# A change to a kernel

A Trainium2 kernel in Tile. Each change is traced through the code before it is run; then its result is given, and at the end why.

## The inputs

From the reference program:

~~~python
D_MODEL = 1024
BATCH = 1
SEQ = 1024
DEPTH = 1
HEAD_DIM = 64
ATTN_WIDTH = D_MODEL // 2
N_ATTN_HEADS = ATTN_WIDTH // HEAD_DIM
N_KV_HEADS = 2
GQA_GROUP = N_ATTN_HEADS // N_KV_HEADS
KV_WIDTH = N_KV_HEADS * HEAD_DIM
N_BRANCH = 3
MLP_WIDTH = D_MODEL - ATTN_WIDTH
MLP_GROUP_DIM = 64
N_MLP_GROUPS = MLP_WIDTH // MLP_GROUP_DIM
MIX_WIDTH = ATTN_WIDTH + MLP_WIDTH
IN_SIZES = (ATTN_WIDTH, KV_WIDTH, KV_WIDTH, KV_WIDTH, KV_WIDTH, KV_WIDTH, KV_WIDTH,
            N_BRANCH * N_ATTN_HEADS, MLP_WIDTH, MLP_WIDTH)
IN_WIDTH = sum(IN_SIZES)
CMP_LEN = 32
CMP_STRIDE = 16
CMP_HIDDEN = 256
SLC_LEN = 64
SLC_TOPK = 16
WINDOW = 512
QBLK = 64
CHUNK = 128
D_FF = -(-8 * D_MODEL // (3 * 256)) * 256
ALPHA = (2.0 * DEPTH) ** 0.25
BETA = (8.0 * DEPTH) ** -0.25
LN_EPS = 1e-5
NEG = -1e30
FORCED_SCORE = 1e6
kernel_name = "hymba_nsa_gmlp_deepnorm_adaln"
_first_inputs = setup_inputs
_narrow_inputs = setup_inputs
~~~

The reference program's inputs, by name, type and shape:

~~~text
x: float32 [1, 1024, 1024]
c: float32 [1, 1024]
w_ada: float32 [1, 1024, 6144]
b_ada: float32 [1, 6144]
w_in: float32 [1, 1024, 2328]
cmp_pos: float32 [1, 2, 32, 64]
cmp_w1: float32 [1, 2, 2048, 256]
cmp_w2: float32 [1, 2, 256, 64]
vn_g: float32 [1, 512]
vn_b: float32 [1, 512]
w_s: float32 [1, 8, 128, 128]
b_s: float32 [1, 8, 128]
out_g: float32 [1, 1024]
w_o: float32 [1, 1024, 1024]
ln1_g: float32 [1, 1024]
ln1_b: float32 [1, 1024]
w1: float32 [1, 1024, 2816]
w3: float32 [1, 1024, 2816]
w2: float32 [1, 2816, 1024]
ln2_g: float32 [1, 1024]
ln2_b: float32 [1, 1024]
~~~

## The kernel

This version passes the check below.

~~~python
from contextlib import ExitStack
import concourse.bass as bass
import concourse.tile as tile
from concourse import mybir
from concourse.masks import make_identity
from concourse._compat import with_exitstack
F32 = mybir.dt.float32
F32R = mybir.dt.float32r
AF = mybir.ActivationFunctionType
ALU = mybir.AluOpType
AX = mybir.AxisListType.X
PSUM = bass.MemoryType.PSUM
MULT, ADD, SUB = ALU.mult, ALU.add, ALU.subtract
S = 1024
D = 1024
NT = 8
NK = 8
NH = 8
FF = 2816
NF = FF // 128
ALPHA = 2.0 ** 0.25
EPS = 1e-5
BIG = 4.0e32
SLOPE = [2.0 ** -(h + 1) for h in range(NH)]
OFF = {"q": 0, "kc": 512, "vc": 640, "ksl": 768, "vsl": 896, "kwn": 1024, "vwn": 1152, "gt": 1280, "u": 1304, "v": 1816}
NOSYNC = mybir.DependencyInfo(mybir.DependencyClass.NoSync, mybir.DependencyReason.DATA)
NB, NR = 41, 4
PMAX, LEAD, TL = 10, 60.0, 2
WO = {(1, 0): 4}
PEVERY, NPT = 1000, 6
GR = ((0, 1), (1, 1), (2, 1), (3, 1), (4, 2), (6, 2))
W1, W2, NBEF, LATE = range(2), range(2, 4), (0, 1, 2), 0
EO, ES = 6, 1
UA, BG, PK, EW = 5, 0, (2, 2, 2, 2, 2, 2, 2, 2), "V"
def f(ap):
    return ap.bitcast(F32)
@with_exitstack
def hymba_kernel(ctx, tc, x, c, w_ada, b_ada, w_in, cmp_pos, cmp_w1, cmp_w2, vn_g, vn_b, w_s, b_s,
                 out_g, w_o, ln1_g, ln1_b, w1, w3, w2, ln2_g, ln2_b, out, dbg=None):
    nc = tc.nc
    x, out = x[0], out[0]
    w_ada, w_in, w_o, w1, w3, w2 = w_ada[0], w_in[0], w_o[0], w1[0], w3[0], w2[0]
    V_, P_, A_ = nc.vector, nc.gpsimd, nc.scalar
    dma = nc.sync.dma_start
    cst = ctx.enter_context(tc.tile_pool(name="cst", bufs=1))
    blk = ctx.enter_context(tc.tile_pool(name="blk", bufs=1))
    sml = ctx.enter_context(tc.tile_pool(name="sml", bufs=2))
    pss = ctx.enter_context(tc.tile_pool(name="pss", bufs=2, space=PSUM))
    psg = ctx.enter_context(tc.tile_pool(name="psg", bufs=4, space=PSUM))
    cnt, lasth, lastp = [0], [], []
    marks = []
    def nm_(p):
        cnt[0] += 1
        return f"{p}{cnt[0]}"
    def B(nm="b", dt=F32):
        return blk.tile([128, 1024], dt, tag="b", name=nm_(nm), bufs=NB)
    def RAW(nm="raw"):
        return blk.tile([128, 1024], F32, tag="raw", name=nm_(nm), bufs=NR)
    def H2(dt=F32, tag="h2"):
        return sml.tile([128, 512], dt, tag=tag, name=nm_(tag), bufs=NPT if tag == "pt" else 4)
    def G(nm="g"):
        return psg.tile([128, 512], F32, tag="g", name=nm_(nm), bufs=3)
    def S2(nm="s"):
        return pss.tile([128, 2, 512], F32, tag="s", name=nm_(nm))
    def order(a, b):
        tc.add_manual_dep(a.ins, b.ins.name, NOSYNC, reason="order")
        return a
    def load(o, i, la=4):
        d = dma(o, i)
        if len(marks) >= la:
            order(d, marks[-la])
        return d
    def mm3(o, lh, rh, start, stop, after=None):
        a = nc.tensor.matmul(o, lh[0], rh[0], start=start, stop=False)
        if after is not None:
            order(a, after)
        nc.tensor.matmul(o, lh[0], rh[1], start=False, stop=False)
        r = nc.tensor.matmul(o, lh[1], rh[0], start=False, stop=stop)
        if stop:
            marks.append(r)
    def rnd(e, o, i):
        if e == "A":
            A_.activation(o, i, AF.Copy)
        elif e == "P":
            P_.tensor_scalar(o, i, 1.0, 0.0, MULT, ADD)
        else:
            V_.tensor_copy(o, i)
    def sub(o, i, h):
        return V_.tensor_tensor(o, i, f(h), SUB)
    def g64(ap):
        return ap.rearrange("p (g d) -> p g d", d=64)
    def bc64(ap, n):
        return ap.unsqueeze(2).to_broadcast([128, n, 64])
    ident = cst.tile([128, 128], F32, name="ident")
    make_identity(nc, ident)
    ones = cst.tile([128, 128], F32, name="ones")
    V_.memset(ones, 1.0)
    mhalf = cst.tile([128, 1], F32, name="mhalf")
    V_.memset(mhalf, -0.5)
    def rstd(o, v, n, scale):
        V_.tensor_scalar(o, v, scale, EPS, MULT, ADD)
        lastp[:] = [P_.tensor_tensor(o, o, mhalf.to_broadcast([128, n]), ALU.pow)]
    def trans4(p, src):
        for j in range(4):
            nc.tensor.transpose(out=p[:, j * 128:(j + 1) * 128], in_=src(j), identity=ident)
    seq = [None]
    def dseq(o, i):
        d = dma(o, i)
        if seq[0] is not None:
            order(d, seq[0])
        seq[0] = d
    rows = B("rows")
    dseq(rows[0:8, 0:128], c.rearrange("o (k p) -> (o k) p", p=128))
    pc = G("pc")
    nc.tensor.transpose(out=pc[:, 0:8], in_=rows[0:8, 0:128], identity=ident[0:8, 0:8])
    ccol = cst.tile([128, 8], F32, name="ccol")
    V_.tensor_copy(ccol, pc[:, 0:8])
    cact = cst.tile([128, 8], F32, name="cact")
    A_.activation(cact, ccol, AF.Tanh, scale=0.5)
    V_.scalar_tensor_tensor(cact, cact, 1.0, ccol, ADD, MULT)
    V_.tensor_scalar(cact, cact, 0.5, None, MULT)
    adat, xt = {}, []
    def load_ada(q, n):
        for k4 in range(0, NK, 4 // n):
            t = B("ada")
            tv = t.rearrange("p (k a n) -> p k a n", k=4 // n, a=2)
            for a in range(2):
                dseq(tv[:, :, a, :], w_ada[k4 * 128:(k4 + 4 // n) * 128, a * 1024 + q * 128:a * 1024 + (q + n) * 128]
                     .rearrange("(k p) n -> p k n", p=128))
            for k in range(4 // n):
                adat[q, k4 + k] = t[:, k * 256 * n:(k + 1) * 256 * n]
    def load_x(hf, j):
        xb = B("x")
        dseq(xb.rearrange("p (t n) -> p t n", t=4),
             x[hf * 512:(hf + 1) * 512, j * 256:(j + 1) * 256].rearrange("(t p) n -> p t n", p=128))
        xt.append(xb)
    def split(raw, eh="A", el="V", n=1024):
        h, l = B("wH", F32R)[:, :n], B("wL", F32R)[:, :n]
        rnd(eh, h, raw)
        if el == "P":
            P_.tensor_tensor(l, raw, f(h), SUB)
        else:
            sub(l, raw, h)
        return h, l
    wvr, wkr, wv, wkc = [], [], [], []
    def load_wv(k2):
        wvr.append(B("wvr"))
        dseq(wvr[k2].rearrange("p (k n) -> p k n", k=2),
             w_in[k2 * 256:(k2 + 1) * 256, OFF["v"]:OFF["v"] + 512].rearrange("(k p) n -> p k n", p=128))
    def load_wkc(k2):
        wkr.append(RAW("wkr")[:, 0:512])
        dseq(wkr[k2].rearrange("p (k n) -> p k n", k=2),
             w_in[k2 * 256:(k2 + 1) * 256, OFF["kc"]:OFF["kc"] + 256].rearrange("(k p) n -> p k n", p=128))
    def split_start(q):
        if q % 2 == 0:
            h, l = split(wvr[q // 2], "A", EW)
            for i in range(2):
                wv.append((h[:, i * 512:(i + 1) * 512], l[:, i * 512:(i + 1) * 512]))
            h, l = split(wkr[q // 2], "A", EW, 512)
            for i in range(2):
                wkc.append((h[:, i * 256:(i + 1) * 256], l[:, i * 256:(i + 1) * 256]))
    for q, n in GR:
        load_ada(q, n)
        if q % 2 == 0:
            load_x(0, q // 2)
        if q == 0:
            dseq(rows[0:48, 128:256], b_ada.rearrange("o (k p) -> (o k) p", p=128))
            for i, v in enumerate((ln1_g, ln1_b, out_g)):
                dseq(rows[i * 8:8 + i * 8, 256:384], v.rearrange("o (k p) -> (o k) p", p=128))
            dseq(rows[24:32, 256:384], b_s[0])
            for i in range(2):
                dseq(rows[0:64, 384 + i * 64:448 + i * 64], cmp_pos[0].rearrange("a l d -> (a l) d"))
        if q % 2 == 0:
            load_wv(q // 2)
            load_wkc(q // 2)
    for j in range(4):
        load_x(1, j)
    cols = cst.tile([128, 80], F32, name="cols")
    pc = G("pc")
    nc.tensor.transpose(out=pc[:, 0:48], in_=rows[0:48, 128:256], identity=ident[0:48, 0:48])
    nc.tensor.transpose(out=pc[:, 48:80], in_=rows[0:32, 256:384], identity=ident[0:32, 0:32])
    nc.tensor.transpose(out=pc[:, 80:144], in_=rows[0:64, 384:512], identity=ident[0:64, 0:64])
    posT = cst.tile([128, 64], F32, name="posT")
    V_.tensor_copy(cols, pc[:, 0:80])
    V_.tensor_copy(posT, pc[:, 80:144])
    bcol, l1g, l1b, og, bs = cols[:, 0:48], cols[:, 48:56], cols[:, 56:64], cols[:, 64:72], cols[:, 72:80]
    mod = cst.tile([128, 4, 8], F32, name="mod")
    def ada_fma(acc, w, k, k0=0):
        if k == k0:
            V_.tensor_scalar(acc, w, cact[:, k:k + 1], None, MULT)
        else:
            V_.scalar_tensor_tensor(acc, w, cact[:, k:k + 1], acc, MULT, ADD)
    def ada_cols(acc, m, j0, c0, n):
        r = sml.tile([128, 2, n], F32, name="adr")
        p = [G("pm") for _ in range(n // 2)] or [G("pm")]
        for a in range(2):
            for i in range(n):
                z = a * n + i
                nc.tensor.transpose(out=p[z // 4][:, z % 4 * 128:(z % 4 + 1) * 128], in_=acc[:, a, i * 128:(i + 1) * 128], identity=ident)
        for z, pp in enumerate(p):
            w = min(2 * n, 4)
            V_.tensor_reduce(out=r.rearrange("p a i -> p (a i)")[:, z * 4:z * 4 + w],
                             in_=pp[:, 0:w * 128].rearrange("p (i q) -> p i q", q=128), op=ADD, axis=AX)
        for a in range(2):
            j = j0 + a
            V_.scalar_tensor_tensor(mod[:, m + a, c0:c0 + n], r[:, a, :], float(a), bcol[:, j * 8 + c0:j * 8 + c0 + n], ADD, ADD)
    def affine_split(p, sc, sh, h, l, e="V"):
        t = H2()
        A_.activation(h, p, AF.Identity, scale=sc, bias=sh)
        if e == "V":
            A_.activation(t, p, AF.Identity, scale=sc, bias=sh)
        else:
            V_.tensor_scalar(t, p, sc, sh, MULT, ADD)
        if e == "P":
            lasth[:] = [P_.tensor_tensor(l, t, f(h), SUB)]
        else:
            lasth[:] = [sub(l, t, h)]
    hH = [B("hH", F32R) for _ in range(NK)]
    hL = [B("hL", F32R) for _ in range(NK)]
    def make_t(k, hf):
        p = G("pt")
        trans4(p, lambda j: xt[hf * 4 + k // 2][:, j * 256 + k % 2 * 128:j * 256 + (k % 2 + 1) * 128])
        return p
    def make_h(k, hf, p):
        cs = slice(hf * 512, hf * 512 + 512)
        affine_split(p, mod[:, 1, k:k + 1], mod[:, 0, k:k + 1], hH[k][:, cs], hL[k][:, cs], "P" if hf else "V")
    def OT(nm="ot"):
        return psg.tile([128, 512], F32, tag="ot", name=nm_(nm), bufs=1)
    def start_mm(k, hf, ts=range(4), kc=True):
        for t in ts:
            sl = slice(hf * 512 + t * 128, hf * 512 + (t + 1) * 128)
            mm3(acc4[t // 2][:, t % 2, :], (hH[k][:, sl], hL[k][:, sl]), wv[k], k == 0, k == NK - 1)
        for a in range(2 if kc else 0):
            wk = [w[:, a * 128:(a + 1) * 128] for w in wkc[k]]
            cs = slice(hf * 512, hf * 512 + 512)
            mm3(acck[a], wk, (hH[k][:, cs], hL[k][:, cs]), k == 0, k == NK - 1)
    def split_w_ws(src, views, small=False):
        raw = RAW()
        rv = raw.rearrange("p (k n) -> p k n", k=NK)
        for (s0, n, d0) in views:
            load(rv[:, :, d0:d0 + n], src[:, s0:s0 + n].rearrange("(k p) n -> p k n", p=128))
        if small:
            r = []
            for a in range(2):
                h, l = H2(F32R, "pt"), H2(F32R, "pt")
                rnd("A", h, raw[:, a * 512:(a + 1) * 512])
                sub(l, raw[:, a * 512:(a + 1) * 512], h)
                r += [(h[:, k * 128:(k + 1) * 128], l[:, k * 128:(k + 1) * 128]) for k in range(4)]
            return r
        h, l = split(raw)
        return [(h[:, k * 128:(k + 1) * 128], l[:, k * 128:(k + 1) * 128]) for k in range(NK)]
    def split_w_ts(src, views, n, per, la=4):
        res = []
        for k0 in range(0, NK, per):
            m = min(per, NK - k0)
            raw = RAW()
            for (s0, w, d0) in views:
                load(raw[:, :per * n].rearrange("p (k n) -> p k n", n=n)[:, :m, d0:d0 + w],
                     src[k0 * 128:(k0 + m) * 128, s0:s0 + w].rearrange("(k p) n -> p k n", p=128), la)
            h, l = B("wH", F32R), B("wL", F32R)
            rnd("A", h[:, :m * n], raw[:, :m * n])
            sub(l[:, :m * n], raw[:, :m * n], h[:, :m * n])
            for i in range(m):
                res.append((h[:, i * n:(i + 1) * n], l[:, i * n:(i + 1) * n]))
        return res
    def proj_ts(t, w, o):
        sl = slice(t * 128, (t + 1) * 128)
        for k in range(NK):
            mm3(o, (hH[k][:, sl], hL[k][:, sl]), w[k], k == 0, k == NK - 1)
    def proj_ws(w, hf, o):
        cs = slice(hf * 512, hf * 512 + 512)
        for k in range(NK):
            mm3(o, w[k], (hH[k][:, cs], hL[k][:, cs]), k == 0, k == NK - 1)
    acc4 = [S2("pv0") for i in range(2)]
    acck = [OT("pkc"), G("pvc")]
    prev = []
    for q, n in GR:
        split_start(q)
        aq, ap_ = H2()[:, 0:n * 256], H2()[:, 0:n * 256]
        P_.tensor_scalar(ap_, adat[q, 0], cact[:, 0:1], 0.0, MULT, ADD)
        for k in range(1, PK[q]):
            tp = H2()[:, 0:n * 256]
            P_.tensor_scalar(tp, adat[q, k], cact[:, k:k + 1], 0.0, MULT, ADD)
            P_.tensor_tensor(ap_, ap_, tp, ADD)
        for k in range(PK[q], NK):
            ada_fma(aq, adat[q, k], k, PK[q])
        V_.tensor_tensor(aq, aq, ap_, ADD)
        pt = [make_t(q, 0)]
        w = [(k, r, r == W2) for k in prev for r in (W1, W2)]
        nb = NBEF[len(prev)]
        for k, r, kc in w[:nb]:
            start_mm(k, 0, r, kc)
        ada_cols(aq.rearrange("p (a n) -> p a n", a=2), 0, 0, q, n)
        if n == 2 and not LATE:
            pt.append(make_t(q + 1, 0))
        make_h(q, 0, pt[0])
        m = nb + (len(w) - nb) // 2
        for k, r, kc in w[nb:m]:
            start_mm(k, 0, r, kc)
        if n == 2 and LATE:
            pt.append(make_t(q + 1, 0))
        for k, r, kc in w[m:]:
            start_mm(k, 0, r, kc)
        if n == 2:
            make_h(q + 1, 0, pt[1])
        prev = list(range(q, q + n))
    for k in prev:
        start_mm(k, 0)
    kT = [B("kT") for _ in range(2)]
    vn = [None] * 4
    def v_gelu(t, o):
        if t % 2 == 0:
            vn[t // 2] = B("vn")
        A_.activation(vn[t // 2][:, (t % 2) * 512:(t % 2) * 512 + 512], o, AF.Gelu_apprx_tanh)
    def norm_v(pairs):
        st = [sml.tile([128, 32], F32, name="st") for _ in pairs]
        for i, t2 in enumerate(pairs):
            a = yield
            order(V_.tensor_reduce(out=st[i][:, 0:16], in_=g64(vn[t2]), op=ADD, axis=AX), a)
            V_.tensor_scalar(st[i][:, 0:16], st[i][:, 0:16], 1.0 / 64, None, MULT)
            a = yield
            order(V_.tensor_tensor(g64(vn[t2]), g64(vn[t2]), bc64(st[i][:, 0:16], 16), SUB), a)
        for i, t2 in enumerate(pairs):
            sq = B("sq")
            A_.activation(sq, vn[t2], AF.Square)
            a = yield
            order(V_.tensor_reduce(out=st[i][:, 16:32], in_=g64(sq), op=ADD, axis=AX), a)
            rstd(st[i][:, 16:32], st[i][:, 16:32], 16, 1.0 / 64)
        for i, t2 in enumerate(pairs):
            gv, g2 = vn[t2], vn[t2].rearrange("p (n d) -> p n d", n=2)
            a = yield
            order(V_.tensor_tensor(g64(gv), g64(gv), bc64(st[i][:, 16:32], 16), MULT), a)
            a = yield
            order(V_.tensor_tensor(g2, g2, vng.unsqueeze(1).to_broadcast([128, 2, 512]), MULT), a)
            a = yield
            order(V_.tensor_tensor(g2, g2, vnb.unsqueeze(1).to_broadcast([128, 2, 512]), ADD), a)
    def advance(gen, after, n):
        for _ in range(n):
            try:
                gen.send(after)
            except StopIteration:
                return
    for hf in range(2):
        if hf:
            wu = split_w_ts(w_in, [(OFF["u"], 512, 0)], 512, 2, 5)
            acc4 = [S2("pv0") for i in range(2)]
            acck = [OT("pkc"), G("pvc")]
            pt = make_t(0, 1)
            for k in range(NK):
                make_h(k, 1, pt)
                if k < NK - 1:
                    pt = make_t(k + 1, 1)
                start_mm(k, 1)
        for a in range(2):
            rnd("VA"[a], kT[a][:, hf * 512:hf * 512 + 512], acck[a])
        for t in range(4):
            v_gelu(hf * 4 + t, acc4[t // 2][:, t % 2, :])
        if hf == 0:
            vngb = B("vngb")
            vng, vnb = vngb[:, 0:512], vngb[:, 512:1024]
            dma(vng, vn_g[0:1].to_broadcast([128, 512]))
            dma(vnb, vn_b[0:1].to_broadcast([128, 512]))
    ws_raw = B("ws")
    wsv = ws_raw.rearrange("p (g s) -> p g s", g=8)
    dma(wsv, w_s[0].rearrange("g t s -> t g s"))
    bgs = [[]]
    def bgstep(n=1):
        for _ in range(n):
            for q in bgs:
                if q:
                    q.pop(0)()
    def lazy(nm):
        c_ = []
        def get():
            if not c_:
                c_.append(B(nm))
            return c_[0]
        return get
    def ada_tiles(src, acc, bias=None):
        def one(k):
            t = RAW("ada")
            for a in range(2):
                load(t[:, a * 512:(a + 1) * 512], src(k, a), 3)
            if k == 0 and bias is not None:
                P_.memset(acc(), 0.0)
                load(acc()[0:1], bias, 3)
                V_.scalar_tensor_tensor(acc(), t, cact[:, 0:1], acc(), MULT, ADD)
            else:
                ada_fma(acc(), t, k)
        for k in range(NK):
            bgs[0].append(lambda k=k: one(k))
        for _ in range(3):
            bgs[0].append(lambda: None)
    rowt = {}
    def ada_row(j, nm):
        acc = lazy("acc")
        ada_tiles(lambda k, a: w_ada[k * 128:(k + 1) * 128, j * 1024 + a * 512:j * 1024 + (a + 1) * 512], acc,
                  b_ada[0:1, j * 1024:(j + 1) * 1024])
        def fin():
            o = rowt[nm] = B(nm)
            for hf in range(2):
                p = G("pr")
                nc.tensor.matmul(p, ones, acc()[:, hf * 512:hf * 512 + 512], start=True, stop=True)
                V_.tensor_scalar(o[:, hf * 512:hf * 512 + 512], p, 1.0, None, ADD)
        bgs[0].append(fin)
    ada_row(2, "g1r")
    for hf in range(2):
        acc_ = lazy("acc")
        ada_tiles(lambda k, a, hf=hf: w_ada[k * 128:(k + 1) * 128, (3 + a) * 1024 + hf * 512:(3 + a) * 1024 + (hf + 1) * 512], acc_)
        bgs[0].append(lambda hf=hf, acc_=acc_: ada_cols(acc_().rearrange("p (a n) -> p a n", a=2), 2, 3, hf * 4, 4))
    A2 = cst.tile([128, 8], F32, name="A2")
    B2 = cst.tile([128, 8], F32, name="B2")
    def fin_ab():
        V_.tensor_tensor(A2, l1g, mod[:, 3, :], MULT)
        V_.tensor_tensor(B2, l1b, mod[:, 3, :], MULT)
        V_.tensor_tensor(B2, B2, mod[:, 2, :], ADD)
    bgs[0].append(fin_ab)
    kcH = cst.tile([128, 2, 64], F32R, name="kcH")
    kcL = cst.tile([128, 2, 64], F32R, name="kcL")
    vcm = [cst.tile([128, 128], F32R, name=f"vcm{i}") for i in range(2)]
    cmps = {}
    def cmp_blk(a, q):
        bb = cmps[a, q] = B("blk")
        bv = bb.rearrange("p (l v n) -> p l v n", l=8, v=2)
        V_.memset(bv[:, :, :, 63:64], 0.0)
        for lp in range(2):
            for kv in range(2):
                base = kT[a][kv * 64:kv * 64 + 64, q * 16 + lp:q * 16 + lp + 1]
                iv = bass.AP(tensor=base.tensor, offset=base.offset, ap=[list(base.ap[0]), [2, 8], [16, 63]])
                pv = posT[kv * 64:kv * 64 + 64, a * 32 + q * 16 + lp:a * 32 + q * 16 + lp + 15:2].unsqueeze(2).to_broadcast([64, 8, 63])
                o = bv[lp * 64:lp * 64 + 64, :, kv, 0:63]
                (V_ if kv or lp else P_).tensor_tensor(o, iv, pv, ADD)
    def cmp_mm(a, q, l4):
        if q == 0 and l4 == 0:
            cmps[a] = OT("hid")
        raw = RAW()
        r0 = (q * 8 + l4) * 128
        load(raw.rearrange("p (l n) -> p l n", l=4), cmp_w1[0, a, r0:r0 + 512].rearrange("(l p) n -> p l n", p=128))
        for l in range(4):
            nc.tensor.matmul(cmps[a][:, 0:256], cmps[a, q][:, (l4 + l) * 128:(l4 + l + 1) * 128], raw[:, l * 256:(l + 1) * 256],
                             start=q == 0 and l4 + l == 0, stop=q == 1 and l4 + l == 7)
    def cmp_fin(a):
        cb = B("cb")
        hs, hT = cb[:, 0:256], cb[:, 256:512].rearrange("p (a n) -> p a n", a=2)
        w2a = cb[:, 512:640].rearrange("p (a d) -> p a d", a=2)
        w2d = cb[:, 640:896].rearrange("p (a z d) -> p a z d", a=2, z=2)
        load(w2a, cmp_w2[0, a].rearrange("(i p) d -> p i d", p=128))
        A_.activation(hs, cmps[a][:, 0:256], AF.Gelu_apprx_tanh)
        yield
        p = G("ph")
        for i in range(2):
            nc.tensor.transpose(out=p[:, i * 128:(i + 1) * 128], in_=hs[:, i * 128:(i + 1) * 128], identity=ident)
        V_.tensor_copy(cb[:, 256:512], p[:, 0:256])
        yield
        p = G("pk2")
        if a == 0:
            for i in range(2):
                V_.tensor_copy(w2d[:, :, i, :], w2a)
            for i in range(2):
                nc.tensor.matmul(p[:, 0:128], w2d[:, i].rearrange("p z d -> p (z d)"), hT[:, i, :], start=(i == 0), stop=(i == 1))
            kf = kcH.rearrange("p v n -> p (v n)")
            rnd("A", kf, p[:, 0:128])
            sub(kcL.rearrange("p v n -> p (v n)"), p[:, 0:128], kf)
        else:
            for i in range(2):
                nc.tensor.matmul(p[:, 0:64], hT[:, i, :], w2a[:, i, :], start=(i == 0), stop=(i == 1))
            for kv in range(2):
                src = p[kv * 64:kv * 64 + 64, 0:64]
                for z in range(2):
                    rnd("A", vcm[kv][z * 64:z * 64 + 64, 0:64], src)
                v0 = vcm[kv][kv * 64:kv * 64 + 64]
                for z in range(2):
                    sub(vcm[kv][z * 64:z * 64 + 64, 64:128], src, v0[:, 0:64])
    ym, ymb = [], []
    def proj_u(t):
        if t % 2 == 0:
            yb = B("ym")
            ymb.append(yb)
            ym.extend([yb[:, 0:512], yb[:, 512:1024]])
        o = G("pu")
        proj_ts(t, wu, o)
        A_.activation(ym[t], o, AF.Gelu_apprx_tanh)
    for a in range(2):
        for q in range(2):
            cmp_blk(a, q)
    proj_u(0)
    proj_u(1)
    bgstep(BG)
    P_.affine_select(out=wsv, in_=wsv, pattern=[[0, 8], [-1, 128]], compare_op=ALU.is_ge, fill=0.0, base=0, channel_multiplier=1)
    wsT = B("wsT")
    for a in range(2):
        p = G("pws")
        trans4(p, lambda j: ws_raw[:, (a * 4 + j) * 128:(a * 4 + j + 1) * 128])
        rnd("A", wsT[:, a * 512:a * 512 + 512], p)
    nv = norm_v((0, 1))
    next(nv)
    advance(nv, lasth[0], 12)
    fins = [cmp_fin(a) for a in range(2)]
    for a in range(2):
        for q in range(2):
            for l4 in (0, 4):
                cmp_mm(a, q, l4)
        next(fins[a])
        proj_u(2 + a)
        bgstep(BG)
        next(fins[a])
    proj_u(4)
    bgstep(BG)
    for a in range(2):
        next(fins[a], None)
    def gating(t2):
        vv = vn[t2].rearrange("p (n g d) -> p n g d", n=2, d=64)
        for g in range(0, 8, 4):
            o = G("psv")
            for gg in range(4):
                nc.tensor.matmul(o[:, gg * 128:(gg + 1) * 128], wsT[:, (g + gg) * 128:(g + gg + 1) * 128], vv[:, :, g + gg, :],
                                 start=True, stop=True)
            for gg in range(4):
                yv = ymb[t2].rearrange("p (n g d) -> p n g d", n=2, d=64)[:, :, g + gg, :]
                lasth[:] = [V_.scalar_tensor_tensor(yv, o[:, gg * 128:(gg + 1) * 128].rearrange("p (n d) -> p n d", d=64),
                                        bs[:, g + gg:g + gg + 1], yv, ADD, MULT)]
    wvg = split_w_ts(w_in, [(OFF["vsl"], 128, 0), (OFF["vwn"], 152, 128)], 280, 3)
    for t in range(UA, NT):
        proj_u(t)
        bgstep()
        if t >= 6:
            gating(t - 6)
    def rms(y, n):
        st = sml.tile([128, 16], F32, name="st8")[:, 0:n]
        sq = (H2() if n == 8 else B("sq"))[:, 0:n * 64]
        A_.activation(sq, y, AF.Square)
        V_.tensor_reduce(out=st, in_=g64(sq), op=ADD, axis=AX)
        rstd(st, st, n, 1.0 / 64)
        P_.tensor_tensor(g64(y), g64(y), bc64(st, n), MULT)
    def q_weights(pr):
        return split_w_ws(w_in, [(pr * 64, 64, 0), (pr * 64 + 256, 64, 64)], pr % 2 == 1)
    V = []
    gate = cst.tile([128, 8, 24], F32, name="gate")
    for t in range(NT):
        if t % 2 == 0:
            vb = B("V", F32R)
            V += [vb[:, 0:512], vb[:, 512:1024]]
        if t == 3:
            wks = split_w_ws(w_in, [(OFF["ksl"], 128, 0)])
            wkw = split_w_ws(w_in, [(OFF["kwn"], 128, 0)])
        o = G("pvg")
        proj_ts(t, wvg, o[:, 0:280])
        vv = V[t].rearrange("p (b z d) -> p b z d", b=4, z=2)
        ov = o[:, 0:256].rearrange("p (b d) -> p b d", d=64)
        rnd("A", vv[:, :, 0, :], ov)
        r = sub(vv[:, :, 1, :], ov, vv[:, :, 0, :])
        A_.activation(gate[:, t, :], o[:, 256:280], AF.Tanh, scale=0.5)
        bgstep()
        if t == 0:
            nv = norm_v((2, 3))
            next(nv)
        advance(nv, r, 2)
        if t == 7:
            gating(2)
    gv2 = gate.rearrange("p t g -> p (t g)")
    V_.tensor_scalar(gv2, gv2, 0.5, 0.5, MULT, ADD)
    g0 = gate[:, 0, :].rearrange("p (h b) -> p h b", b=3)[:, :, 0]
    P_.affine_select(out=g0, in_=g0, pattern=[[0, 8]], compare_op=ALU.is_ge, fill=0.0, base=-31, channel_multiplier=1)
    KHb = {(br, hf): B("KH", F32R) for br in range(2) for hf in range(2)}
    KLb = {(br, hf): B("KL", F32R) for br in range(2) for hf in range(2)}
    KH = lambda br, kv, hf: KHb[br, hf][:, kv * 512:(kv + 1) * 512]
    KL = lambda br, kv, hf: KLb[br, hf][:, kv * 512:(kv + 1) * 512]
    for br in range(2):
        if br:
            wq = q_weights(0)
        for hf in range(2):
            o = G("pk")
            proj_ws(wkw if br else wks, hf, o)
            for kv in range(2):
                ps = slice(kv * 64, kv * 64 + 64)
                po = slice(64 - kv * 64, 128 - kv * 64)
                kh = KH(br, kv, hf)
                rnd("A", kh[ps], o[ps])
                sub(KL(br, kv, hf)[ps], o[ps], kh[ps])
                dma(f(kh[po]), f(kh[ps]))
                dma(f(KL(br, kv, hf)[po]), f(KL(br, kv, hf)[ps]))
            bgstep(2)
            if br == 0 and hf == 0:
                gating(3)
            rms(ymb[br * 2 + hf], 16)
    Qb = {(kv, hf, p): B("Q", F32R) for kv in range(2) for hf in range(2) for p in range(2)}
    Q = lambda h, hf: Qb[h // 4, hf, h % 4 // 2][:, (h % 2) * 512:(h % 2) * 512 + 512]
    def q_group(pr, hf):
        o = G("pq")
        proj_ws(wq, hf, o)
        for a in range(2):
            h = pr + 4 * a
            sc = 0.125 / SLOPE[h]
            ps = slice(a * 64, a * 64 + 64)
            po = slice(64 - a * 64, 128 - a * 64)
            qt = Q(h, hf)
            A_.activation(qt[ps], o[ps], AF.Copy, scale=sc)
            V_.scalar_tensor_tensor(qt[po], o[ps], sc, f(qt[ps]), MULT, SUB)
        bgstep(2)
    for pr in range(4):
        wn = q_weights(pr + 1) if pr < 3 else None
        if pr < 3:
            q_group(pr, 0)
        else:
            bgstep(100)
        q_group(pr, 1)
        wq = wn or wq
    distm, dwc = B("distm"), B("dwc")
    distw, distc = dwc[:, 0:640], dwc[:, 640:760]
    order(P_.iota(distm, pattern=[[1, 1024]], base=-896, channel_multiplier=-1, allow_small_or_imprecise_dtypes=True), marks[-2])
    P_.affine_select(out=distm, in_=distm, pattern=[[-1, 1024]], compare_op=ALU.is_ge, fill=-BIG, base=896, channel_multiplier=1)
    P_.affine_select(out=distw, in_=distm[:, 384:1024], pattern=[[1, 640]], compare_op=ALU.is_ge, fill=-BIG, base=-1,
                     channel_multiplier=-1)
    order(P_.iota(distc, pattern=[[16, 120]], base=31 - 896, channel_multiplier=-1, allow_small_or_imprecise_dtypes=True), marks[-2])
    P_.affine_select(out=distc, in_=distc, pattern=[[-16, 120]], compare_op=ALU.is_ge, fill=-BIG, base=896 - 31, channel_multiplier=1)
    def softmax(P, ps, master, slope, nm, den):
        V_.tensor_tensor_reduce(out=P, in0=ps, in1=master, scale=-slope, scalar=3.0e38, op0=ADD, op1=ALU.min, accum_out=nm)
        A_.activation(P, P, AF.Exp, scale=-1.0, bias=nm, accum_out=den)
    ORDER = list(range(NT - 1, -1, -1))
    ATT = ORDER
    units = [(i, kv, br) for i in ATT for kv in range(2) for br in (0, 2, 1)]
    Y = [None] * NT
    ots, stt, PP = {}, {}, {}
    def span(u):
        i, kv, br = u
        if br == 0:
            return 0, 64
        return (0 if br == 1 else max(0, i - 4) * 128), (i + 1) * 128
    def gcol(i, h, br):
        return gate[:, i, h * 3 + br:h * 3 + br + 1]
    def stage_a(u, hh, pre=False):
        i, kv, br = u
        hf = i // 4
        qs = slice((i % 4) * 128, (i % 4) * 128 + 128)
        lo, hi = span(u)
        if hh == 0:
            stt[u] = sml.tile([128, 3, 4], F32, name="ast", bufs=6)
        st = stt[u]
        ps = S2("ps").rearrange("p a n -> p (a n)")
        if br == 0:
            Pc = PP[u, 0] = sml.tile([128, 4, 64], F32, name="Pc", bufs=2)
            for hh in range(4):
                o = ps[:, hh * 256:hh * 256 + 256]
                ql = Q(kv * 4 + hh, hf)[:, qs]
                nc.tensor.matmul(o, ql, kcH[:, kv:kv + 1, :].to_broadcast([128, 4, 64]), start=True, stop=False)
                nc.tensor.matmul(o, ql, kcL[:, kv:kv + 1, :].to_broadcast([128, 4, 64]), start=False, stop=True)
            for hh in range(4):
                softmax(Pc[:, hh, :], ps[:, hh * 256:hh * 256 + 64], distc[:, 56 - 8 * i:120 - 8 * i], SLOPE[kv * 4 + hh],
                        st[:, 0, hh:hh + 1], st[:, 1, hh:hh + 1])
            V_.reciprocal(st[:, 2, :], st[:, 1, :])
            for hh in range(4):
                P_.tensor_scalar(Pc[:, hh, :], Pc[:, hh, :], st[:, 2, hh:hh + 1], gcol(i, kv * 4 + hh, 0), MULT, MULT)
            return
        h = kv * 4 + hh
        W = hi - lo
        cuts = []
        for kf in range(2):
            a, b = max(lo, kf * 512), min(hi, kf * 512 + 512)
            if a >= b:
                continue
            if b - a < 256:
                if a == kf * 512:
                    b = a + 256
                else:
                    a = b - 256
            cuts.append((kf, ps[:, a:b], slice(a - kf * 512, b - kf * 512)))
        for kf, o, ks in cuts:
            nc.tensor.matmul(o, Q(h, hf)[:, qs], KH(br - 1, kv, kf)[:, ks], start=True, stop=False)
        for kf, o, ks in cuts:
            nc.tensor.matmul(o, Q(h, hf)[:, qs], KL(br - 1, kv, kf)[:, ks], start=False, stop=True)
        if i >= 4:
            P = (RAW("P") if pre else B("P"))[:, 0:W]
        else:
            if hh % 2 == 0:
                PP[u, "b"] = B("P")
            P = PP[u, "b"][:, (hh % 2) * 512:(hh % 2) * 512 + W]
        PP[u, hh] = P
        m = distm[:, 1024 - W:1024] if br == 1 else distw[:, 640 - W:640]
        softmax(P, ps[:, lo:hi], m, SLOPE[h], st[:, 0, hh:hh + 1], st[:, 1, hh:hh + 1])
        V_.reciprocal(st[:, 2, hh:hh + 1], st[:, 1, hh:hh + 1])
        P_.tensor_scalar(P, P, st[:, 2, hh:hh + 1], gcol(i, h, br), MULT, MULT)
    nt_ = [0]
    def stage_t(u, j):
        i, kv, br = u
        lo, hi = span(u)
        pt = G("pt")
        ph = H2(F32R, "pt")
        if br == 0:
            for hh in range(4):
                nc.tensor.transpose(out=pt[0:64, hh * 128:(hh + 1) * 128], in_=PP[u, 0][:, hh, :], identity=ident)
            rnd("A", ph[0:64], pt[0:64])
            sub(ph[64:128], pt[0:64], ph[0:64])
            return ph, None
        trans4(pt, lambda hh: PP[u, hh][:, j * 128 - lo:(j + 1) * 128 - lo])
        pl = H2(F32R, "pt")
        nt_[0] += 1
        if nt_[0] % PEVERY == 0:
            t = H2()
            A_.activation(t, pt, AF.Copy)
            rnd("P", ph, t)
            P_.tensor_tensor(pl, t, f(ph), SUB)
        else:
            rnd("A", ph, pt)
            sub(pl, pt, ph)
        return ph, pl
    def stage_v(u, j, hl):
        i, kv, br = u
        if br == 0:
            ots[i, kv] = OT()
            nc.tensor.matmul(ots[i, kv], vcm[kv], hl[0], start=True, stop=False)
            return
        ot = ots[i, kv]
        vs = V[j][:, ((br - 1) * 2 + kv) * 128:((br - 1) * 2 + kv + 1) * 128]
        last = br == 1 and j == i
        nc.tensor.matmul(ot, vs, hl[0], start=False, stop=False)
        r = nc.tensor.matmul(ot, vs, hl[1], start=False, stop=last)
        if last:
            marks.append(r)
            ots[i, kv] = H2()
            A_.activation(ots[i, kv], ot, AF.Copy)
    def stage_e(i, kv):
        po = G("po")
        trans4(po, lambda hh: ots[i, kv][:, hh * 128:(hh + 1) * 128])
        if Y[i] is None:
            yb = B("y")
            Y[i - i % 2], Y[i - i % 2 + 1] = yb[:, 0:512], yb[:, 512:1024]
        V_.tensor_reduce(out=Y[i][:, kv * 256:kv * 256 + 256].rearrange("p (h d) -> p h d", d=64),
                         in_=po.rearrange("p (h z d) -> p h d z", z=2, d=64), op=ADD, axis=AX)
        if kv == 1:
            rms(Y[i], 8)
    asteps, csteps = [], []
    for n, u in enumerate(units):
        lo, hi = span(u)
        w = 2.0 if u[2] == 0 else (hi - lo) / 128.0
        asteps += [(n, u, hh, w) for hh in range(1 if u[2] == 0 else 4)]
        csteps += [(n, u, j) for j in ([0] if u[2] == 0 else range(lo // 128, hi // 128))]
    na, adone, cdone, live = 5, 10.0, 0.0, 4.0
    for an, au, hh, w in asteps[:na]:
        stage_a(au, hh, True)
    q_group(3, 0)
    tq, eq = [], []
    wo = []
    wor = []
    def load_wo():
        k = len(wor)
        wor.append(RAW("wor"))
        load(wor[k], w_o[k * 128:(k + 1) * 128], 3)
    def ln_stats(r):
        st6 = sml.tile([128, 2, 6], F32, name="st6")
        mv = sml.tile([128, 4], F32, name="mv")
        for a in range(2):
            V_.bn_stats(st6[:, a, :], r[:, a * 512:a * 512 + 512])
        V_.bn_aggr(mv[:, 0:2], st6)
        rstd(mv[:, 2:3], mv[:, 1:2], 1, 1.0)
        return mv
    def make_y(t):
        yH, yL = B("yH", F32R), B("yL", F32R)
        for a in range(2):
            p = G("py")
            trans4(p, lambda j: (ym[t] if a else Y[t])[:, j * 128:(j + 1) * 128])
            sl = slice(a * 512, a * 512 + 512)
            rnd("A", yH[:, sl], p)
            sub(yL[:, sl], p, yH[:, sl])
        return yH, yL
    R = Z = [None] * NT
    h2H, h2L = {}, {}
    def make_h2(hf):
        for k in range(NK):
            if k % 2 == 0:
                b1, b2 = B("h2H", F32R), B("h2L", F32R)
            cs = slice((k % 2) * 512, (k % 2) * 512 + 512)
            h2H[hf, k], h2L[hf, k] = b1[:, cs], b2[:, cs]
            p = (OT("pz") if k % 2 else G("pz")) if hf else S2("pz")[:, 0, :]
            trans4(p, lambda j: Z[hf * 4 + j][:, k * 128:(k + 1) * 128])
            affine_split(p, A2[:, k:k + 1], B2[:, k:k + 1], h2H[hf, k], h2L[hf, k], "VW"[k % 2])
            yield
    def residual(hf):
        for r in Z[hf * 4:hf * 4 + 4]:
            order(P_.tensor_tensor(r, r, lag, MULT), lastp[0])
            P_.tensor_tensor(r, r, lab, ADD)
    def advance_h2(n=1):
        for _ in range(n):
            if h2gen:
                next(h2gen[0], None)
    def split_wo(k):
        if k >= len(wor):
            load_wo()
        h, l = B("woH", F32R), B("woL", F32R)
        A_.activation(h, wor[k], AF.Copy, scale=og[:, k:k + 1])
        V_.scalar_tensor_tensor(l, wor[k], og[:, k:k + 1], f(h), MULT, SUB)
        wo.append((h, l))
    h2gen = []
    groups = [(ORDER[0:2], [1] * 8)] + [([t], [8]) for t in ORDER[2:6]] + [(ORDER[6:8], [2, 2, 1, 1, 1, 1])]
    def out_proj(ts, chunks, ys, os_):
        k0 = 0
        for kn in chunks:
            for (yH, yL), o in zip(ys, os_):
                for hf in range(2):
                    cs = slice(hf * 512, hf * 512 + 512)
                    for k in range(k0, k0 + kn):
                        ks = slice(k * 128, k * 128 + 128)
                        mm3(o[:, hf, :], (yH[:, ks], yL[:, ks]), (wo[k][0][:, cs], wo[k][1][:, cs]), k == 0, k == NK - 1)
                    if kn > 1:
                        advance_h2()
            k0 += kn
            yield
    os0, early, first = [], None, None
    def start_wo():
        nonlocal first
        ts = groups[0][0]
        split_wo(0)
        ys = [make_y(ts[0])]
        yield
        ys.append(make_y(ts[1]))
        yield
        os0[:] = [S2("pwo") for t in ts]
        first = out_proj(*groups[0], ys, os0)
        for k in range(1, NK):
            split_wo(k)
            next(first)
            yield
    NC_ = len(csteps)
    for n in range(NC_ + TL):
        if n < NC_:
            un, u, j = csteps[n]
            if u[2] == 0 and (u[0], u[1]) in WO:
                for k in range(WO[u[0], u[1]]):
                    load_wo()
            while na < len(asteps):
                an, au, hh, w = asteps[na]
                if an > un and (live >= PMAX or adone - cdone >= LEAD):
                    break
                stage_a(au, hh)
                adone += w
                live += (au[2] != 0) * (1.0 if au[0] >= 4 else 0.5)
                na += 1
            tq.append((u, j, stage_t(u, j)))
        if n >= TL:
            u, j, hl = tq.pop(0)
            stage_v(u, j, hl)
            cdone += 2.0 if u[2] == 0 else 4.0
            if u[2] and (j + 1) * 128 == span(u)[1]:
                live -= 4.0 if u[0] >= 4 else 2.0
                if u[2] == 1:
                    eq.append((n + 2, u[0], u[1]))
        if n >= NC_ - EO and early is None:
            early = start_wo()
        if early and n >= NC_ - EO and (n - NC_ + EO) % ES == 0:
            next(early, None)
        while eq and (n >= eq[0][0] or n == NC_ + TL - 1):
            _, i, kv = eq.pop(0)
            stage_e(i, kv)
    ada_row(5, "g2r")
    for _ in early:
        pass
    for n_, (ts, chunks) in enumerate(groups):
        for t in ts:
            Z[t] = B("z")
            load(Z[t], x[t * 128:(t + 1) * 128])
        if n_:
            os_ = [S2("pwo") for t in ts]
            first = out_proj(ts, chunks, ynext, os_)
        else:
            os_ = os0
        for _ in first:
            pass
        if n_ < len(groups) - 1:
            ynext = [make_y(t) for t in groups[n_ + 1][0]]
        bgstep(4)
        for t, o in zip(ts, os_):
            z = Z[t]
            for a in range(2):
                hs = slice(a * 512, a * 512 + 512)
                v = H2()
                V_.tensor_tensor(v, o[:, a, :], rowt["g1r"][:, hs], MULT)
                V_.scalar_tensor_tensor(z[:, hs], z[:, hs], ALPHA, v, MULT, ADD)
            mv = ln_stats(z)
            V_.tensor_scalar(z, z, mv[:, 0:1], mv[:, 2:3], SUB, MULT)
        if t == 4:
            h2gen.append(make_h2(1))
    advance_h2(100)
    h2gen[:] = [make_h2(0)]
    def load_up(src, f0):
        ra = []
        for a in range(2):
            raw = RAW()
            ra.append(raw)
            load(raw.rearrange("p (k n) -> p k n", k=4),
                 src[a * 512:(a + 1) * 512, f0 * 128:(f0 + 2) * 128].rearrange("(k p) n -> p k n", p=128))
        return ra
    def split_up(ra, ff):
        h, l = B("wH", F32R), B("wL", F32R)
        for a in range(2):
            iv = ra[a].rearrange("p (k n) -> p k n", k=4)[:, :, ff * 128:(ff + 1) * 128]
            hv = h[:, a * 512:a * 512 + 512].rearrange("p (k n) -> p k n", k=4)
            lv = l[:, a * 512:a * 512 + 512].rearrange("p (k n) -> p k n", k=4)
            rnd("A", hv, iv)
            sub(lv, iv, hv)
        return h, l
    def up(w13, hf, aH, aL):
        cs = slice(hf * 512, hf * 512 + 512)
        o = []
        for w in w13:
            p = OT("pf") if len(H2S) in (1, 2, 3, 4) and len(o) else G("pf")
            for k in range(NK):
                ws = slice(k * 128, k * 128 + 128)
                mm3(p, (w[0][:, ws], w[1][:, ws]), (h2H[hf, k], h2L[hf, k]), k == 0, k == NK - 1)
                if k % 4 == 3 and H2S:
                    advance_h2(H2S.pop(0))
            o.append(p)
        s = H2()
        A_.activation(s, o[0], AF.Silu)
        V_.tensor_tensor(s, s, o[1], MULT)
        rnd("A", aH[:, cs], s)
        sub(aL[:, cs], s, aH[:, cs])
    def finish(z, t):
        (P_ if t == NT - 3 else V_).tensor_tensor(z, z, l2g, MULT)
        P_.tensor_tensor(z, z, l2b, ADD)
        dma(out[t * 128:(t + 1) * 128], z)
    H2S = [0, 0, 1, 1, 1, 1, 2, 2]
    lag = B("lag")
    load(lag, ln1_g[0:1].to_broadcast([128, 1024]))
    P_.tensor_scalar(lag, lag, ALPHA, 0.0, MULT, ADD)
    lab = B("lab")
    load(lab, ln1_b[0:1].to_broadcast([128, 1024]))
    P_.tensor_scalar(lab, lab, ALPHA, 0.0, MULT, ADD)
    residual(1)
    sizes = [2] * 9 + [4]
    f0 = 0
    for g, nf in enumerate(sizes):
        acts, w2s, ws = [], [], []
        for ff in range(nf):
            if ff % 2 == 0:
                r1, r3 = load_up(w1, f0 + ff), load_up(w3, f0 + ff)
            if g or ff == 0:
                ws.append((split_up(r1, ff % 2), split_up(r3, ff % 2)))
                if g == 0:
                    ws.append((split_up(r1, 1), split_up(r3, 1)))
            acts.append((B("aH", F32R), B("aL", F32R)))
            for hf in (1, 0) if g else (1,):
                up(ws[ff], hf, *acts[ff])
        if g == 0:
            advance_h2(100)
            residual(0)
            for ff in range(nf):
                up(ws[ff], 0, *acts[ff])
        for ff in range(nf):
            raw = RAW("w2r")
            r0 = (f0 + ff) * 128
            load(raw, w2[r0:r0 + 128])
            V_.tensor_tensor(raw, raw, rowt["g2r"], MULT)
            w2s.append(split(raw))
        f0 += nf
        fin = g == len(sizes) - 1
        if fin:
            l2g, l2b = B("l2g"), B("l2b")
            load(l2g, ln2_g[0:1].to_broadcast([128, 1024]), 2)
            load(l2b, ln2_b[0:1].to_broadcast([128, 1024]), 2)
        def down(o, t, hf, ff):
            ts_ = slice(t * 128, t * 128 + 128)
            cs = slice(hf * 512, hf * 512 + 512)
            mm3(o[hf], [a[:, ts_] for a in acts[ff]], [w[:, cs] for w in w2s[ff]], ff == 0, ff == nf - 1,
                marks[-1] if fin and t >= 6 and ff == 0 else None)
        pd_ = {}
        for t in range(NT):
            if t % 2 == 0:
                os_ = []
                for tt in (t, t + 1):
                    if t == (NT - 2 if fin else 2):
                        os_.append([G("pd"), OT("pd") if tt % 2 else G("pd")])
                    else:
                        p = pd_[tt] = S2("pd")
                        os_.append([p[:, 0, :], p[:, 1, :]])
                if t == 0:
                    for ff in range(nf):
                        for tt in range(2):
                            for hf in range(2):
                                down(os_[tt], tt, hf, ff)
            o = os_[t % 2]
            if t >= 2:
                for hf in range(2):
                    for ff in range(nf):
                        down(o, t, hf, ff)
            if not fin:
                if t in (2, 3):
                    for a in range(2):
                        hs = slice(a * 512, a * 512 + 512)
                        V_.tensor_tensor(R[t][:, hs], R[t][:, hs], o[a], ADD)
                else:
                    V_.tensor_tensor(R[t], R[t], pd_[t].rearrange("p a n -> p (a n)"), ADD)
                continue
            st6 = sml.tile([128, 2, 6], F32, name="st6")
            mv = sml.tile([128, 4], F32, name="mv")
            hs = [slice(a * 512, a * 512 + 512) for a in range(2)]
            for a in range(2):
                V_.tensor_tensor(R[t][:, hs[a]], R[t][:, hs[a]], o[a], ADD)
                V_.bn_stats(st6[:, a, :], R[t][:, hs[a]])
            V_.bn_aggr(mv[:, 0:2], st6)
            rstd(mv[:, 2:3], mv[:, 1:2], 1, 1.0)
            z = B("zo")
            if t < NT - 2:
                P_.tensor_scalar(mv[:, 3:4], mv[:, 0:1], mv[:, 2:3], -1.0, MULT, MULT)
                A_.activation(z, R[t], AF.Identity, scale=mv[:, 2:3], bias=mv[:, 3:4])
                if t:
                    finish(*late)
                late = (z, t)
                continue
            if t == NT - 2:
                finish(*late)
            for h in hs:
                V_.scalar_tensor_tensor(z[:, h], R[t][:, h], mv[:, 0:1], l2g[:, h], SUB, MULT)
            for h in hs:
                V_.scalar_tensor_tensor(z[:, h], z[:, h], mv[:, 2:3], l2b[:, h], MULT, ADD)
                dma(out[t * 128:(t + 1) * 128, h], z[:, h])
_INS = ["x", "c", "w_ada", "b_ada", "w_in", "cmp_pos", "cmp_w1", "cmp_w2", "vn_g", "vn_b", "w_s", "b_s",
        "out_g", "w_o", "ln1_g", "ln1_b", "w1", "w3", "w2", "ln2_g", "ln2_b"]
def kernel(**inputs):
    import numpy as _np
    import concourse.bacc as _bacc
    from concourse.bass_utils import run_bass_kernel_spmd as _run
    nc = _bacc.Bacc("TRN2", target_bir_lowering=False, num_devices=1)
    arrays, args = {}, []
    for name in _INS:
        a = _np.ascontiguousarray(inputs[name])
        arrays[f"in_{name}"] = a
        args.append(nc.dram_tensor(f"in_{name}", a.shape, mybir.dt.from_np(a.dtype), kind="ExternalInput").ap())
    o = nc.dram_tensor("out_0", (1, S, D), F32, kind="ExternalOutput").ap()
    with tile.TileContext(nc, schedule_with_timeline_sim=True) as tc:
        hymba_kernel(tc, *args, o)
    r = _run(nc, [arrays], core_ids=[0])
    return r.results[0]["out_0"]
~~~

## The check

Each version is built for the chip and then run in the instruction-level simulator with its race detector on. The run must end, and the outputs must be finite and agree with the reference within bounds. A version can fail by a data race, a semaphore race, a deadlock, NaN or inf, wrong values, a read of memory that it has not written, or a refusal by the build. The simulator fills memory that was never written with NaN and refuses most reads of bytes that still belong to an earlier tile. Tile gives a tile its slot at its first write; tiles of one tag take their slots in the order in which the code first writes them, while other ready work may be reordered; a deadlock over slots is found when the kernel is built.

## Change 1, to the kernel above

~~~diff
--- before.py
+++ after.py
@@ -30,7 +30,7 @@
 PEVERY, NPT = 1000, 6
 GR = ((0, 1), (1, 1), (2, 1), (3, 1), (4, 2), (6, 2))
 W1, W2, NBEF, LATE = range(2), range(2, 4), (0, 1, 2), 0
-EO, ES = 6, 1
+EO, ES = 2, 1
 UA, BG, PK, EW = 5, 0, (2, 2, 2, 2, 2, 2, 2, 2), "V"
 def f(ap):
     return ap.bitcast(F32)
~~~

### Trace

1. The diff has one hunk: the `EO` half of `EO, ES = 6, 1` becomes 2, and `ES` stays 1. `EO` is read only in the attention loop: `if n >= NC_ - EO and early is None: early = start_wo()` and `if early and n >= NC_ - EO and (n - NC_ + EO) % ES == 0: next(early, None)`. What moves is the place in code order of `start_wo`. It touches tag "b" (`woH`, `woL`, `yH`, `yL`), tag "raw" (`wor`), PSUM tag "g" (`py`) and PSUM tag "s" (`os0`).

2. Trip counts. The loop is `for n in range(NC_ + TL)` with TL = 2, so n ends at NC_+1. Before, the generator was advanced for n = NC_-6 .. NC_+1, eight times. Now it is advanced for n = NC_-2 .. NC_+1, four times. Any value modulo 1 is 0, so each of these trips advances it.

3. What the generator yields: trip 1 is `split_wo(0)` and `make_y(7)`; trip 2 is `make_y(6)`; trip 3 allocates `os0`, builds `first`, runs `split_wo(1)` and `next(first)` for chunk k=0; trips 4 to 9 do k = 2..7. With four trips the loop stops after k=2. Are k = 3..7 lost? No: `for _ in early: pass` after the loop drains them. `early` is not None there, since n = NC_-2 is reached. The eighth chunk is run by `for _ in first: pass` in the groups loop, where n_ = 0 takes `os_ = os0`, already filled.

4. Does each chunk find its weights? Chunk k is run after `split_wo(k+1)`, so `wo[k]` exists; the last chunk k=7 runs after `split_wo(7)`. The start flag is `k == 0` and the stop flag `k == NK - 1`, unchanged. Each half `o[:, hf, :]` is a bank of its own in a two-bank tile, so the groups do not clear one another's written-bits.

5. Are `Y[7]` and `Y[6]` ready? ORDER runs 7 down to 0. `stage_e` for i = 7 and 6 is queued by `eq.append((n + 2, ...))` and traced long before the i = 0 steps. The last six csteps are exactly i = 0, three per kv (one for br 0, one for br 2, one for br 1, since its spans are 128 wide). The reads thus follow the writes in code order.

6. PSUM tag "s" has two slots, and `os0` takes both. Could a later `stage_a` ask for one and wait for ever? At n = NC_-2 the current unit is (0,1,2), and `an > un` admits a break only for unit (0,1,1), the last. For that one, could the lookahead still be pending when `os0` is made at n = NC_? At n = NC_-1 its own unit is current, so `an > un` is false and every remaining step is traced. At n = NC_ nothing of `stage_a` is left. The move only puts `os0` later relative to these.

7. Tag "raw" has four slots. `WO = {(1, 0): 4}` fills all four with `wor[0..3]`. Is a fifth raw tile written before the first split? After that point `stage_a` in the loop uses `B("P")`, because `pre` is False; `ada_row(5, "g2r")` only appends closures, and `bgstep(4)` comes in the groups loop after the drain. `split_wo(4)` calls `load_wo`, whose slot is freed by the `split_wo(0)` reads already traced. No cycle.

8. Tag "b", 41 slots: `start_wo` takes 4 + 16 = 20. Longest-lived others are `ymb` 4, Y 4 and g1r 1, 29 in all. Near the end also V 2, KH/KL 4, Q 4 and dist 2 for hf 0, 41, plus P tiles. So late `wo` tiles may wait, but for attention work. Does that work need tag "b" slots written later in code? Every `P` tile precedes `os0` as in step 6, and `Y[0]` shares the tile made with `Y[1]`. Under the later start the last five splits stand after all attention steps, so the wait ends.

9. Orderings: `load(wor[k], ..., 3)` adds an edge from `marks[-3]`, always an instruction traced earlier, which cannot wait on the load. `stage_e` needs "g" and "h2" slots; `start_wo` holds "g" only for `py`, evacuated by `rnd("A", ...)` and `sub`. `lastp` is rewritten by `ln_stats` before `residual`, as before.

10. Weighing: the same instructions are traced with the same operands, only later, and each slot demand becomes looser. The riskiest access is the `os0` claim on both "s" slots, closed by the forced `stage_a` at n = NC_-1. The likely effect is less overlap at the attention tail. Forecast: it passes.

Verdict before the run: it passes the check (chance of passing: 96 in 100).

### Result

The version passed the check.

## Why change 1 passed

A near version deadlocked:

~~~text
DeadlockException: Deadlock detected!
Tile ps1024_5426 (needed by I-5427, InstMatmult from kernel.py::668) is waiting for a slot of tag 's' of pool 'pss' (bufs=2); all of that tag's slots are held by pwo1015_5389, pwo1016_5390.
Tile wor1066_5630 (needed by I-5631, InstDMACopy from kernel.py::69) is waiting for a slot of tag 'raw' of pool 'blk' (bufs=4); all of that tag's slots are held by wor1052_5558, wor1059_5589, wor952_5094, wor953_5096.
If the tiles on a line above must be live at the same time, raise bufs= for their tag or give some of them another tag.
  line 1028, in kernel: with tile.TileContext(nc, schedule_with_timeline_sim=True) as tc:
~~~

From that version to this one:

~~~diff
--- before.py
+++ after.py
@@ -31,5 +31,5 @@
 GR = ((0, 1), (1, 1), (2, 1), (3, 1), (4, 2), (6, 2))
 W1, W2, NBEF, LATE = range(2), range(2, 4), (0, 1, 2), 0
-EO, ES = 12, 2
+EO, ES = 2, 1
 UA, BG, PK, EW = 5, 0, (2, 2, 2, 2, 2, 2, 2, 2), "V"
 def f(ap):
~~~

The easiest break is `os0[:] = [S2("pwo") for t in ts]`. Tag "s" has two slots, and `os0` holds both until the group's results are read after the loop. Any later `stage_a` would ask for a third.

`an > un and (live >= PMAX or adone - cdone >= LEAD)` decides when the last unit, (0,1,1), is traced. By hand, `live` stands at 10 before it at n = NC_-8 and NC_-7. The `stage_v` at NC_-7 lowers it to 8, so its four steps are traced at NC_-6. With `EO, ES = 2, 1` the third trip of `start_wo` falls at NC_, after all of them. In the kernel before the change it fell at NC_-4, also after.

With 12 and 2 the third trip fell at NC_-8, two trips too early. Counting names from `pwo1016` makes `ps1024` the first score tile of (0,1,1). It waits for `pwo1015` and `pwo1016`. Its `P` is a tag "b" tile, and first writes within a tag keep code order, so later `woH` and `woL` likely wait behind it. Then `wor952` and `wor953` stay unread, `wor1066` gets no slot, and `out_proj` cannot finish. The message names the "s" and "raw" waits; the "b" link comes from the code and the slot rule given with the check.

On a chip. No chip run of this version is shown, and a pass in the simulator leaves that open.

The trace in hindsight. The forecast was right. Step 6 decided it: it asked whether a `stage_a` could still want an "s" slot after `os0`, and closed that by the forced tracing at NC_-1. That bound is sound but late; the last steps are traced at NC_-6.

Step 8's "V 2" is 1, since i = 1 and 0 read only `V[0]` and `V[1]`, which share one tile; its sum of 41 becomes 40. The `KH`, `KL`, `Q` and mask tiles in it have no reader traced after NC_-6.

Step 9's "always an instruction traced earlier, which cannot wait on the load" fails as a rule: `ps1024` is traced before `wor1066` and in the near version waits on it through slots. The pass settles the "b" and "raw" doubts for the build.

To carry over. When a change moves the point where long-lived tiles take every slot of a PSUM tag, find by hand the trip at which the last other user of that tag that must run before those tiles are read is traced, and check that the claim comes after it in code order.
